# A change to a kernel

A Trainium2 kernel in raw Bass. Each change is traced through the code before it is run; then its result is given, and at the end why.

## The inputs

From the reference program:

~~~python
D_MODEL = 1024
BATCH = 1
SEQ = 512
DEPTH = 1
CHUNK = 64
NORM_EPS = 1e-6
N_HEADS_A = 4
HEAD_DIM_A = 128
KEY_DIM_A = N_HEADS_A * HEAD_DIM_A
VAL_DIM_A = N_HEADS_A * HEAD_DIM_A
CONV_WIDTH = 4
CONV_DIM = 2 * KEY_DIM_A + VAL_DIM_A
N_Q_HEADS_B = 8
N_KV_HEADS_B = 2
GQA_GROUP = N_Q_HEADS_B // N_KV_HEADS_B
HEAD_DIM_B = 64
Q_DIM_B = N_Q_HEADS_B * HEAD_DIM_B
KV_DIM_B = N_KV_HEADS_B * HEAD_DIM_B
WINDOW = 128
WINDOW_CHUNKS = WINDOW // CHUNK
IN_PROJ_WIDTHS = (CONV_DIM, VAL_DIM_A, N_HEADS_A, N_HEADS_A, Q_DIM_B, KV_DIM_B, KV_DIM_B, D_MODEL, D_MODEL)
IN_PROJ_DIM = sum(IN_PROJ_WIDTHS)
N_EXPERT_GROUPS = 4
EXPERTS_PER_GROUP = 4
N_EXPERTS = N_EXPERT_GROUPS * EXPERTS_PER_GROUP
TOP_K_IN_GROUP = 2
D_FF_EXPERT = 256
kernel_name = "hybrid_deltanet_swa_hmoe_block"
_drawn_inputs = setup_inputs
def setup_inputs(seed: int = 0) -> dict:
    key = jax.random.key(seed)
    ks = jax.random.split(key, 20)
    f32 = jnp.float32
    L = DEPTH
    def dense(k, shape, fan_in):
        return jax.random.normal(k, shape, f32) * fan_in ** -0.5
    def gain(k, shape):
        return 1.0 + 0.02 * jax.random.normal(k, shape, f32)
    dt = jnp.exp(jax.random.uniform(ks[5], (L, N_HEADS_A), f32, jnp.log(1e-3), jnp.log(1e-1)))
    return {
        "x": jax.random.normal(ks[0], (BATCH, SEQ, D_MODEL), f32),
        "norm_mix_w": gain(ks[1], (L, D_MODEL)),
        "w_in": dense(ks[2], (L, D_MODEL, IN_PROJ_DIM), D_MODEL),
        "conv_w": dense(ks[3], (L, CONV_WIDTH, CONV_DIM), CONV_WIDTH),
        "a_log": jnp.log(jax.random.uniform(ks[4], (L, N_HEADS_A), f32, 1.0, 16.0)),
        "dt_bias": dt + jnp.log(-jnp.expm1(-dt)),
        "delta_norm_w": gain(ks[6], (L, HEAD_DIM_A)),
        "sinks": 0.5 * jax.random.normal(ks[7], (L, N_Q_HEADS_B), f32),
        "w_out_a": dense(ks[8], (L, VAL_DIM_A, D_MODEL), VAL_DIM_A),
        "w_out_b": dense(ks[9], (L, Q_DIM_B, D_MODEL), Q_DIM_B),
        "w_out": dense(ks[10], (L, D_MODEL, D_MODEL), D_MODEL),
        "norm_ffn_w": gain(ks[11], (L, D_MODEL)),
        "w_router_group": dense(ks[12], (L, D_MODEL, N_EXPERT_GROUPS), D_MODEL),
        "b_router_group": 0.01 * jax.random.normal(ks[13], (L, N_EXPERT_GROUPS), f32),
        "w_router_expert": dense(ks[14], (L, D_MODEL, N_EXPERTS), D_MODEL),
        "b_router_expert": 0.01 * jax.random.normal(ks[15], (L, N_EXPERTS), f32),
        "w_gate": dense(ks[16], (L, N_EXPERTS, D_MODEL, D_FF_EXPERT), D_MODEL),
        "w_up": dense(ks[17], (L, N_EXPERTS, D_MODEL, D_FF_EXPERT), D_MODEL),
        "w_down": dense(ks[18], (L, N_EXPERTS, D_FF_EXPERT, D_MODEL), D_FF_EXPERT),
        "norm_final_w": gain(ks[19], (D_MODEL,)),
    }
def setup_inputs(seed=0):
    import zlib
    import numpy as np
    out = dict(_drawn_inputs(seed))
    spreads = {}
    factors = {'norm_mix_w': 2.678,
     'delta_norm_w': 12.297,
     'sinks': 64.0,
     'b_router_group': 54.081,
     'b_router_expert': 38.696,
     'norm_final_w': 8.067,
     'norm_ffn_w': 8.0}
    for name, (base, spread) in spreads.items():
        noise = np.random.default_rng([zlib.crc32(name.encode()), seed]).standard_normal(out[name].shape)
        drawn = base * np.exp(spread * noise) if base else spread * noise
        out[name] = __import__('jax').numpy.asarray(drawn.astype(out[name].dtype))
    for name, factor in factors.items():
        out[name] = (out[name] * factor).astype(out[name].dtype)
    return out
~~~

## The kernel

This version passes the check below. Parts that the changes do not touch are left out, as marked.

~~~python
from contextlib import ExitStack
import numpy as np
import concourse.bass as bass
from concourse import mybir
F32 = mybir.dt.float32
F32R = mybir.dt.float32r
ALU = mybir.AluOpType
ACT = mybir.ActivationFunctionType
AX = mybir.AxisListType
P = 128
D = 1024
S = 512
KT = D // P
TT = S // P
# ... lines 15 to 24 left out
NE = NG * EG
# ... lines 26 to 33 left out
C_GB = C_GA + D
U = 2048
RING = 2
# ... lines 37 to 41 left out
Z_ITEMS = KEYS_A // P
SIDE_ITEMS = 2 * (U_BRANCH - U_SIDE)
CONV_ITEMS = CONV // P
# ... lines 45 to 49 left out
KIND_G, KIND_U, KIND_D = 0, 1, 2
OVER = 2 * S // P - 1
UNITS = NE + OVER
SEQ = [0, 1, 2, 3]
# ... lines 54 to 57 left out
UH = U // 2
# ... lines 59 to 61 left out
def build(nc, a, out):
    ctx = ExitStack()
    cursor = [16512]
    def at(name, shape, dt, offset):
        return nc.alloc_sbuf_tensor_at(name, shape, dt, offset=offset)
# ... lines 67 to 72 left out
    with ctx:
        def sem(name):
            return ctx.enter_context(nc.semaphore(name))
        raw = [new(f"w_raw{i}", [P, U]) for i in range(RING)]
        whi = [new(f"w_hi{i}", [P, U], F32R) for i in range(RING)]
        wlo = [new(f"w_lo{i}", [P, U], F32R) for i in range(RING)]
        r_g = region(4 * 3 * 4 * S)
        r_h = region(4 * 2 * KT * S)
        h_hi = at("h_hi", [P, KT, S], F32R, r_h)
        h_lo = at("h_lo", [P, KT, S], F32R, r_h + 4 * KT * S)
        m_hi = at("merged_hi", [P, KT, S], F32R, r_h)
        m_lo = at("merged_lo", [P, KT, S], F32R, r_h + 4 * KT * S)
# ... lines 85 to 93 left out
        r_x = region(4 * TT * D)
        x = at("x_T", [P, TT, D], F32, r_x)
        gt = [at(f"gates_F{j}", [P, 4, S], F32, o) for j, o in enumerate((r_x, r_x + 8192, r_g + 16384, r_g))]
        r_o = region(4 * TT * D + 64)
        ob_hi = at("oB_hi", [P, 4, S], F32R, r_o)
        ob_lo = at("oB_lo", [P, 4, S], F32R, r_o + 4 * 4 * S)
        y = at("y_T", [P, TT, D], F32, r_x)
# ... lines 101 to 103 left out
        front = [at(f"row_sums{i}", [P, HA, P], F32, o) for i, o in enumerate((r_o + 8256, r_o + 10304, r_tmp, r_tmp + 2048))]
        dec_l = [at(f"decay_to_earlier{i}", [P, HA, P], F32, r_o + 12352 + 2048 * i) for i in range(2)]
        sq_kq = at("square_kq_T", [P, HA, P], F32, r_tmp + 12288)
        junk = at("square_junk", [P, D], F32, r_tmp)
        junk_f = at("square_junk_final", [P, D], F32, r_main)
# ... lines 109 to 123 left out
        pb = [at(f"probs{i}", [P, GRP, 2 * P], F32, o) for i, o in enumerate((r_x + 6144, r_tmp))]
# ... lines 125 to 139 left out
        ffn_raw = 16512
        eraw = [at(f"ew_raw{i}", [P, UH], F32, (r_g if i < 6 else r_b) + 4096 * (i % 6)) for i in range(EXPERT_RING)]
        gu_at = (r_main, ffn_raw)
        gu_hi = [at(f"gate_up_hi{i}", [P, 2, KT, FF], F32R, gu_at[i]) for i in range(2)]
        gu_lo = [at(f"gate_up_lo{i}", [P, 2, KT, FF], F32R, gu_at[i] + 16384) for i in range(2)]
        dn_hi = at("down_hi", [P, 2, D], F32R, ffn_raw + 32768)
# ... lines 146 to 152 stand in the diff
        xg = [at(f"unit_tokens{i}", [P, D], F32, r_h + 4096 * i) for i in range(2)]
        ot = [at(f"unit_out{i}", [P, D], F32, r_h + 8192 + 4096 * i) for i in range(2)]
        xs_hi = [at(f"unit_in_hi{i}", [P, KT, P], F32R, r_h + 16384 + 8192 * i) for i in range(2)]
        xs_lo = [at(f"unit_in_lo{i}", [P, KT, P], F32R, r_h + 20480 + 8192 * i) for i in range(2)]
        eg = at("gate_silu", [P, FF], F32, r_b + 8192)
        ea = [at(f"hidden_T{i}", [P, FF], F32, r_b + 9216 + 1024 * i) for i in range(2)]
        ea_hi = at("hidden_hi", [P, 2, P], F32R, r_tmp + 12288)
        ea_lo = at("hidden_lo", [P, 2, P], F32R, r_tmp + 13312)
        nfin = at("norm_final_b", [P, D], F32, r_tmp + 4096)
        nffn = at("norm_ffn_b", [P, D], F32, r_tmp + 8192)
        pair = [at(f"expert_rows{k}", [P, TT, D], F32, r_main + 16384 * k) for k in range(2)]
        out_t = at("out_T", [P, TT, D], F32, ffn_raw)
# ... lines 165 to 194 left out
        assert rt_at[0] <= r_o + 4 * TT * D + 64, rt_at[0] - r_o
# ... lines 196 to 202 left out
        invT = [at(f"inv_T{i}", [P, HA, P], F32, o) for i, o in enumerate((r_tmp + 12288, room))]
        mxs, nmx, esk, sms, den = ([at(f"{n_}{i}", [P, GRP], F32, room + 2048 + 64 * q + 32 * i) for i in range(2)]
                                   for q, n_ in enumerate(("score_max", "score_max_neg", "sink_term", "prob_sum", "prob_norm")))
        cols = new("small_cols", [P, 65])
        ssq = new("sum_squares", [P, TT])
        rst = new("rms_factor", [P, TT])
# ... lines 209 to 227 left out
        before = new("earlier_tokens", [P, P])
# ... lines 229 to 241 left out
        ridx = new("row_index", [P, UNITS + 1, 2], I32)
# ... lines 243 to 245 left out
        ps = [ctx.enter_context(nc.psum_tensor(f"bank{i}", [P, S], F32)) for i in range(8)]
        x_in = [sem(f"x_in{t}") for t in range(TT)]
        small_in = sem("small_in")
        raw_in = [sem(f"raw_in{i}") for i in range(RING)]
# ... lines 250 to 252 left out
        hi_done, lo_done = sem("w_hi_done"), sem("w_lo_done")
# ... lines 254 to 285 left out
        rows_out = sem("ffn_rows_out")
# ... lines 287 to 289 left out
        ot_out = [sem(f"unit_rows_out{i}") for i in range(2)]
# ... lines 291 to 293 left out
        xt_ps, xs_hi_done, xs_lo_done = sem("unit_in_ps"), sem("unit_in_hi_done"), sem("unit_in_lo_done")
        gu_ps, gsilu, hid_done, hidt_ps = sem("gate_up_ps"), sem("gate_silu_done"), sem("hidden_done"), sem("hidden_F_ps")
        hid_hi, hid_lo, dn_ps, ot_done = sem("hidden_hi_done"), sem("hidden_lo_done"), sem("down_ps"), sem("unit_out_done")
        pair_in = [sem(f"expert_rows_in{t}") for t in range(TT)]
        tok_added = sem("y_added")
        pool_set = sem("gpsimd_set")
        IDENT_SET, CONSTS, DIST_SET, ROUTE_CONSTS, ZERO_SET, SUB_DONE = range(1, 7)
        choice_step = sem("choice_step")
        GD_IN, ED_IN, SEL_DONE, EXPERTS_KNOWN = range(1, 5)
# ... lines 303 to 308 stand in the diff
            if u < 6:
                c0 = P * CONV_ORDER[2 * u]
                return [(r, w_in[:, :, c0:c0 + 256])]
            if u < 8:
                q = w_in[:, :, C_QB:C_QB + HB * DB].rearrange("p k (g j c) -> p k j g c", g=KVB, j=GRP)
                return [(r[:, :, 128 * i + 64 * g:128 * i + 64 * g + 64], q[:, :, 2 * (u - 6) + i, g, :])
                        for i in range(2) for g in range(KVB)]
            if u < U_BRANCH:
# ... lines 317 to 319 left out
                elif v < 2:
# ... lines 321 to 329 left out
            return [(raw[u % RING][:, :].rearrange("p (k n) -> p k n", k=4),
# ... lines 331 to 333 left out
        def raw_value(u):
            return 16 * sum(unit_dmas(v) for v in range(u % RING, u + 1, RING))
# ... lines 336 to 348 left out
        def code_units(b):
            if b < EARLY:
                return ((0, 1), (1, 3), (4, 4), (8, 4), (12, 4))[b]
            return NE + 2 * (b - EARLY), min(2, UNITS - NE - 2 * (b - EARLY))
# ... lines 353 to 359 left out
        def out_count(n_, kh, t=TT - 1):
            return (TT + 1) * n_ + (t + 2 if kh else 1)
        def wait_used(eng, v):
            if v < U_SIDE:
                eng.wait_ge(proj_ps, 2 * (v + 1))
            elif v < U_BRANCH:
                eng.wait_ge(side_ps, 2 * (v - U_SIDE + 1))
            elif v < U_OUT:
# ... lines 368 to 371 left out
        for c in range(3 * UNITS):
            if c < 4:
                owner = c // 2
            elif c >= 3 * UNITS - 2:
                owner = c - 2 * UNITS
            else:
                owner = ((c + 2) // 3, (c - 5) // 3, c // 3)[(c + 2) % 3]
            for half in range(2):
                n = 2 * c + half
                LOADS.append((owner, n % EXPERT_RING))
        LOADS = [sum(1 for o, r in LOADS[:i + 1] if r == LOADS[i][1] and (SEQ[o] < NE) == (SEQ[LOADS[i][0]] < NE))
                 for i in range(len(LOADS))]
        def down_home(u):
# ... lines 385 to 390 stand in the diff
            if kind == KIND_G:
                c = 3 * u - 2 if u > 1 else 2 * u
            elif kind == KIND_U:
                c = 3 * u if u > 1 else 2 * u + 1
            else:
                c = 3 * u + 5 if u < UNITS - 2 else 3 * UNITS - (UNITS - u)
# ... lines 397 to 400 left out
        h_rows = nc.dram_tensor("ffn_rows", (S, D), F32)
        o_rows = nc.dram_tensor("expert_rows_hbm", (2 * S, D), F32)
# ... lines 403 to 407 left out
        kv_ = lambda r: r[:, :].rearrange("p (k n) -> p k n", k=KT)
# ... lines 409 to 420 left out
        @block.sync
        def _(sp):
            for t in range(TT):
                sp.dma_start(x[:, t, :], a["x"][0, t * P:(t + 1) * P, :]).then_inc(x_in[t], 16)
            for u in range(UNITS_PRE):
                if u >= RING:
# ... lines 427 to 432 stand in the diff
                    for b in range(P // BLOCK):
                        bs = slice(BLOCK * b, BLOCK * (b + 1))
                        sp.dma_start(low_hbm[TT * HA * b:TT * HA * (b + 1), :].rearrange("c (i j) -> i c j", i=BLOCK),
                                     low[bs, :, :, bs].rearrange("p t h j -> p (t h) j")).then_inc(scratch_out, 16)
                    sp.wait_ge(scratch_out, 16 * (TT + P // BLOCK))
                    for half in range(2):
                        sp.dma_start(sub_l[64 * half:64 * half + 64, :, :].rearrange("p i j -> p (i j)"),
                                     low_hbm[:, :]).then_inc(low_in, 16)
                if u == U_SIDE + 3:
                    sp.wait_ge(pool_set, SUB_DONE)
                    for half in range(2):
                        for b in range(P // BLOCK):
                            c0 = BLOCK * b + HALF * half
                            p0 = 64 * half + TT * HA * b
                            sp.dma_start(inv_hbm[BLOCK * b:BLOCK * (b + 1), :, c0:c0 + HALF].rearrange("i c n -> c i n"),
                                         sub_x[p0:p0 + TT * HA, :, :]).then_inc(scratch_out, 16)
                    sp.wait_ge(scratch_out, 16 * (TT + 3 * (P // BLOCK)))
                    sp.wait_ge(front_done, TT)
                    sp.dma_start(inv[:, :, :, :].rearrange("p t h c -> p (t h) c"), inv_hbm[:, :, :]).then_inc(inv_in, 16)
                if u == U_SIDE + 4:
                    sp.dma_start(rw_raw[:, :, 0:NG], a["w_router_group"][0].rearrange("(k p) n -> p k n", k=KT)).then_inc(x2_in, 16)
                    sp.dma_start(rw_raw[:, :, NG:], a["w_router_expert"][0].rearrange("(k p) n -> p k n", k=KT)).then_inc(x2_in, 16)
                if u == 1:
                    sp.dma_start(ba_raw[:, :, :], w_in[:, :, C_BA:C_BA + 8]).then_inc(small_in, 16)
                    sp.dma_start(dtb[:, :], a["dt_bias"].to_broadcast([P, HA])).then_inc(small_in, 16)
                    sp.dma_start(alog[:, :], a["a_log"].to_broadcast([P, HA])).then_inc(small_in, 16)
                    sp.dma_start(sinkb[:, :], a["sinks"].to_broadcast([P, HB])).then_inc(small_in, 16)
                    sp.dma_start(brg[:, 0:NG], a["b_router_group"].to_broadcast([P, NG])).then_inc(small_in, 16)
                    sp.dma_start(brg[:, NG:], a["b_router_expert"].to_broadcast([P, NE])).then_inc(small_in, 16)
                    sp.wait_ge(pool_set, ZERO_SET)
                    for t in range(TT):
                        sp.dma_start(inv_hbm[:, HA * t:HA * (t + 1), :],
                                     sub_t[:, :, :].rearrange("p i c -> p (i c)").rearrange("p (h c) -> p h c", h=HA)).then_inc(scratch_out, 16)
            sp.wait_ge(mul_done, 16)
            sp.dma_start(y[:, :, :], a["x"][0].rearrange("(t p) d -> p t d", p=P)).then_inc(x2_in, 16)
            sp.dma_start(nfin[:, :], a["norm_final_w"].rearrange("(o d) -> o d", o=1).to_broadcast([P, D])).then_inc(x2_in, 16)
            sp.dma_start(nffn[:, :], a["norm_ffn_w"].to_broadcast([P, D])).then_inc(x2_in, 16)
            def load(kind, u):
                if SEQ[u] >= NE:
                    return
                for half in range(2):
                    slot, _, count = place(kind, u, half)
                    if count > EXPERT_RING:
                        sp.wait_ge(elo_done, count - EXPERT_RING)
                    src = (w_gate_v, w_up_v, w_down_v)[kind][SEQ[u]]
                    src = src[:, half, :] if kind == KIND_D else src[:, UH * half:UH * (half + 1)]
                    sp.dma_start(eraw[slot][:, :], src).then_inc(eraw_in[slot], 16)
            for u in range(2):
                load(KIND_G, u)
                load(KIND_U, u)
            for t in range(TT):
                if t < TT - 1:
# ... lines 485 to 491 stand in the diff
                load(KIND_U, u + 1)
            load(KIND_D, UNITS - 2)
            load(KIND_D, UNITS - 1)
            sp.wait_ge(ot_out[(UNITS - 2) % 2], 16 * ((UNITS - 2) // 2 + 1))
            sp.wait_ge(ot_out[(UNITS - 1) % 2], 16 * ((UNITS - 1) // 2 + 1))
            sp.wait_ge(gu_ps, UNITS)
            for t in range(TT):
                for k in range(2):
                    sp.dma_start(pair[k][:, t, :], o_rows[S * k + t * P:S * k + (t + 1) * P, :]).then_inc(pair_in[t], 16)
            for t in range(TT):
                sp.wait_ge(fin_done, t + 1)
                sp.dma_start(out[0, t * P:(t + 1) * P, :], out_t[:, t, :]).then_inc(stored, 16)
            sp.wait_ge(stored, 16 * TT)
        @block.gpsimd
        def _(pool):
# ... lines 507 to 553 left out
            for j in range(BLOCK - 1):
# ... lines 555 to 557 left out
                ins = nc.gpsimd.tensor_tensor(sub_x[:, j + 1:, :], sub_x[:, j + 1:, :], sub_t[:, j + 1:, :], ALU.subtract)
# ... lines 559 to 562 left out
            def fetch(u):
# ... lines 564 to 567 left out
                nc.gpsimd.indirect_dma_start(
                    out=xg[u % 2][:, :], out_offset=None, in_=h_rows[:, :],
                    in_offset=bass.IndirectOffsetOnAxis(ap=ridx[:, c, 1:2], axis=0),
                    bounds_check=S - 1, oob_is_err=False).then_inc(xg_in[u % 2], 16)
            def load_extra(kind, u):
                if u >= UNITS or SEQ[u] < NE:
                    return
                x_ = SEQ[u] - NE
                pool.wait_ge(choice_step, EXPERTS_KNOWN)
                for half in range(2):
                    slot, _, count = place(kind, u, half)
                    pool.wait_ge(elo_done, count - EXPERT_RING)
                    c = 2 * (kind == KIND_D) + half
                    nc.gpsimd.indirect_dma_start(
                        out=eraw[slot][:, :], out_offset=None, in_=weight_rows[kind],
                        in_offset=bass.IndirectOffsetOnAxis(ap=wix[:, x_, c:c + 1], axis=0),
# ... lines 584 to 589 stand in the diff
                    bounds_check=2 * S - 1, oob_is_err=False).then_inc(ot_out[u % 2], 16)
            pool.wait_ge(rows_out, 16 * TT)
            for u in range(4):
                fetch(u)
            for u in range(UNITS):
                if u + 4 < UNITS:
                    fetch(u + 4)
# ... lines 597 to 601 left out
        def _(act):
# ... lines 603 to 607 left out
            def split_hi(u):
                act.wait_ge(raw_in[u % RING], raw_value(u))
                if u >= RING:
                    wait_used(act, u - RING)
                act.activation(whi[u % RING][:, :], raw[u % RING][:, :], ACT.Copy).then_inc(hi_done, 1)
            act.dma_start(rows[0:8, :], a["norm_mix_w"][0].rearrange("(k p) -> k p", p=P)).then_inc(rows_in, 16)
            act.dma_start(rows[8:56, :], a["conv_w"][0].rearrange("j (i p) -> (j i) p", p=P)).then_inc(rows_in, 16)
            act.dma_start(rows[56:57, :], a["delta_norm_w"]).then_inc(rows_in, 16)
            act.dma_start(rows[57:65, :], a["norm_ffn_w"][0].rearrange("(k p) -> k p", p=P)).then_inc(rows_in, 16)
            act.wait_ge(fills_set, 1)
            link(act.activation(warm[:, :], epsb[:, :], ACT.Sqrt))
            for t in range(TT):
# ... lines 620 to 629 stand in the diff
            act.wait_ge(small_in, 96)
            act.activation(ba_hi[:, :, :], ba_raw[:, :, :], ACT.Copy).then_inc(ba_hi_done, 1)
            split_hi(1)
            def conv_silu(i):
                act.wait_ge(conv_done, i + 1)
                act.activation(fm[:, CONV_ORDER[i], :], cacc[i % 2][:, :], ACT.Silu).then_inc(silu_done, 1)
            def square_sums(q):
# ... lines 637 to 644 left out
            def decay_exps(t):
                act.wait_ge(dec_in, t + 1)
                act.activation(dec_l[t % 2][:, :, :], dec_l[t % 2][:, :, :], ACT.Exp, scale=-1.0).then_inc(dec_done, 1)
                act.activation(kq[:, t, :, :], kq[:, t, :, :], ACT.Exp).then_inc(dec_done, 1)
                act.activation(front[t][:, :, :], bank4(2 + t % 2), ACT.Exp).then_inc(dec_done, 1)
            for i in range(ITEMS):
                act.wait_ge(proj_ps, i + 1)
                if i < CONV_ITEMS:
# ... lines 653 to 655 left out
                    act.activation(xpad[i % 2][:, 3:3 + S], ps[i % 2][:, :], ACT.Copy).then_inc(proj_evac, 1)
                elif i < 16:
                    act.activation(qb[:, i - 12, :], ps[i % 2][:, :], ACT.Copy).then_inc(proj_evac, 1)
                elif i == 16:
                    act.activation(kb[:, :], ps[i % 2][:, :], ACT.Copy).then_inc(proj_evac, 1)
                else:
                    act.activation(v_f[:, :], ps[i % 2][:, :], ACT.Copy).then_inc(proj_evac, 1)
# ... lines 663 to 666 left out
                if i == 4:
# ... lines 668 to 671 left out
                    link(act.activation(ga3[:, :, :], ga2[:, :, :], ACT.Exp, scale=-1.0))
# ... lines 673 to 683 left out
            act.activation(vb[:, :, :], bank4(4), ACT.Copy).then_inc(vb_done, 1)
            def side_copy(f):
                act.wait_ge(side_ps, f + 1)
                if f < Z_ITEMS:
                    dst = fm[:, CONV_ITEMS + f, :]
                else:
                    dst = gt[(f - Z_ITEMS) // 4][:, (f - Z_ITEMS) % 4, :]
                act.activation(dst, side_bank(f)[:, :], ACT.Copy).then_inc(side_evac, 1)
# ... lines 692 to 700 left out
            for a_ in range(2 * TT):
                m, g = a_ // 2, a_ % 2
                if m:
# ... lines 704 to 706 left out
                    act.activation(pt[:, 0, :, :], bank4(2), ACT.Copy).then_inc(pt_prev, 1)
# ... lines 708 to 710 left out
                act.activation(pt[:, 1, :, :], bank4(3), ACT.Copy).then_inc(pt_cur, 1)
# ... lines 712 to 717 left out
                if g == 1:
                    act.wait_ge(obt_ps, m + 1)
                    act.activation(ob_hi[:, :, m * P:(m + 1) * P], bank4(5), ACT.Copy).then_inc(ob_hi_done, 1)
# ... lines 721 to 730 left out
            def inv_turned(n_):
                act.wait_ge(turn_ps, n_ + 1)
                act.activation(invT[n_ % 2][:, :, :], bank4(2), ACT.Copy).then_inc(turned, 1)
            def low_inv(c):
                act.wait_ge(lx_ps, c + 1)
                act.activation(d_x[:, :, :], bank4(2), ACT.Copy).then_inc(lx_done, 1)
            def gated_hi(m):
                act.wait_ge(oaf_done, m + 1)
                act.activation(oa_hi[:, :, m * P:(m + 1) * P], d_of[:, :, :], ACT.Copy).then_inc(oa_hi_done, 1)
# ... lines 740 to 744 left out
            for m in range(TT):
# ... lines 746 to 750 left out
                act.activation(d_vn[:, :, :], bank4(6), ACT.Copy).then_inc(vn_done, 1)
# ... lines 752 to 771 left out
            for j in range(4):
                act.activation(gt[j][:, :, :], gt[j][:, :, :], ACT.Sigmoid).then_inc(sg_done, 1)
                for r in range(2):
                    act.wait_ge(mul_done, 4 * j + 3 + r)
                    act.activation(m_hi[:, 2 * j + r, :], mrg[:, r, :], ACT.Copy).then_inc(mg_hi, 1)
# ... lines 777 to 779 left out
            def split_expert(kind, u):
                if kind == KIND_D:
                    if u == UNITS - 1:
                        act.wait_ge(gu_ps, u)
                    elif u:
                        act.wait_ge(dn_ps, u)
                    dst = [down_home(u)[0][:, h, :] for h in range(2)]
                else:
                    if u >= 2:
                        act.wait_ge(gu_ps, u - 1)
                    dst = halves(gu_hi[u % 2], kind)
                for half in range(2):
                    slot, arrived, _ = place(kind, u, half)
                    act.wait_ge(raw_sem(u, slot), arrived)
                    act.activation(dst[half], eraw[slot][:, :], ACT.Copy).then_inc(ehi_done, 1)
            for t in range(TT):
# ... lines 796 to 800 left out
                act.activation(hf[0][:, :, t * P:(t + 1) * P], bank4(4 + t % 3), ACT.Copy).then_inc(hf_act, 1)
            def last_features(half):
                for k in range(4):
                    ins = act.activation(last_f[:, 4 * half + k, :], hf[half][:, k, S - P:], ACT.Copy,
                                         scale=cols[:, 57 + 4 * half + k:58 + 4 * half + k])
                return ins
            act.wait_ge(lo_done, split_count(UNITS_PRE - 1))
            act.wait_ge(hf_act, TT)
            last_features(0)
            for t in range(TT):
                act.wait_ge(y_done, 4 + t + 1)
                if t:
                    act.wait_ge(ssq2, t)
                act.activation(junk_m[:, :], y[:, t, :], ACT.Square, accum_out=ssq[:, t:t + 1]).then_inc(ssq2, 1)
                act.wait_ge(ssq2, t + 1)
                act.activation(rst[:, t:t + 1], ssq[:, t:t + 1], ACT.Sqrt, scale=1.0 / D, bias=epsb[:, :]).then_inc(rms_root, 1)
            act.wait_ge(hf_dve, TT)
            last_features(1).then_inc(hf_act, 1)
# ... lines 819 to 825 stand in the diff
            act.wait_ge(choice_step, ED_IN)
            act.activation(dif[:, :], dif[:, :], ACT.Exp).then_inc(choice_exp, 1)
            split_expert(KIND_G, 1)
            split_expert(KIND_U, 1)
            def split_in_hi(u):
                act.wait_ge(xt_ps, u + 1)
                if u >= 2:
                    act.wait_ge(gu_ps, u - 1)
                for h in range(2):
                    act.activation(xs_hi[u % 2][:, 4 * h:4 * h + 4, :], bank4(turn_bank_of(u, h)), ACT.Copy).then_inc(xs_hi_done, 1)
            def unit_out(u):
# ... lines 837 to 844 stand in the diff
                if u:
                    act.wait_ge(gu_ps, u)
                    if u >= 2:
                        act.wait_ge(hid_done, u - 1)
# ... lines 849 to 855 stand in the diff
                if u:
                    if u < UNITS:
                        split_expert(KIND_D, u - 1)
                    act.wait_ge(hidt_ps, u)
                    act.activation(ea_hi[:, :, :], hid_bank(u - 1), ACT.Copy).then_inc(hid_hi, 1)
                if u == UNITS - 1:
# ... lines 862 to 867 stand in the diff
                act.wait_ge(tok_added, t + 1)
                if t:
                    act.wait_ge(ssq2, TT + t)
                act.activation(junk[:, :], y[:, t, :], ACT.Square, accum_out=ssq[:, t:t + 1]).then_inc(ssq2, 1)
                act.wait_ge(ssq2, TT + t + 1)
                act.activation(rst[:, t:t + 1], ssq[:, t:t + 1], ACT.Sqrt, scale=1.0 / D, bias=epsb[:, :]).then_inc(rms_root, 1)
        @block.vector
        def _(dve):
# ... lines 876 to 880 left out
            def split_lo(u):
                s = u % RING
                dve.wait_ge(hi_done, split_count(u))
                dve.tensor_tensor(wlo[s][:, :], raw[s][:, :], whi[s][:, :].bitcast(F32), ALU.subtract).then_inc(lo_done, 1)
            dve.memset(epsb[:, :], EPS).then_inc(fills_set, 1)
            for i in range(EG):
                dve.memset(prio[:, i:i + 1], float(EG - i))
            for t in range(TT):
                if t == 2:
                    dve.wait_ge(rows_ps, 1)
                    dve.tensor_copy(cols[:, :], ps[7][:, 0:65]).then_inc(cols_done, 1)
# ... lines 892 to 902 stand in the diff
            dve.wait_ge(hi_done, split_count(0))
            dve.tensor_tensor(kv_(wlo[0])[:, :, P:], kv_(raw[0])[:, :, P:], kv_(whi[0])[:, :, P:].bitcast(F32),
                              ALU.subtract).then_inc(lo_done, 1)
            for i in range(2):
                dve.memset(xpad[i][:, 0:3], 0.0).then_inc(fills_set, 1)
            dve.wait_ge(ba_hi_done, 1)
            dve.tensor_tensor(ba_lo[:, :, :], ba_raw[:, :, :], ba_hi[:, :, :].bitcast(F32), ALU.subtract).then_inc(ba_lo_done, 1)
# ... lines 910 to 937 left out
            def decay_args(t):
                dve.wait_ge(row_ps, t + 1)
                for h in range(HA):
                    dve.scalar_tensor_tensor(dec_l[t % 2][:, h, :], bank4(2 + t % 2)[:, h, :], gT[:, t, h:h + 1], late[:, :],
                                             ALU.subtract, ALU.add)
                for h in range(HA):
                    ins = dve.scalar_tensor_tensor(kq[:, t, h, :], bank4(2 + t % 2)[:, h, :], gT[:, t, h:h + 1], negm[:, :],
                                                   ALU.subtract, ALU.add)
# ... lines 946 to 959 left out
            for i in range(ITEMS):
# ... lines 961 to 967 left out
                if i == 6:
# ... lines 969 to 971 left out
                    dve.tensor_tensor(gsum[:, 1, :], gsum[:, 2, :], gsum[:, 0, :], ALU.subtract).then_inc(gsum_sub, 1)
# ... lines 973 to 1024 left out
            def score_max(a_):
# ... lines 1026 to 1039 left out
                dve.tensor_tensor(esk[v][:, :], sinkb[:, heads], mxs[v][:, :], ALU.subtract).then_inc(max_done, 1)
            def out_lo(m):
                dve.wait_ge(ob_hi_done, m + 1)
                ts = slice(m * P, (m + 1) * P)
                dve.tensor_tensor(ob_lo[:, :, ts], bank4(5), ob_hi[:, :, ts].bitcast(F32), ALU.subtract).then_inc(ob_lo_done, 1)
# ... lines 1045 to 1084 left out
            def gated_lo(m):
                dve.wait_ge(oa_hi_done, m + 1)
                ts = slice(m * P, (m + 1) * P)
                dve.tensor_tensor(oa_lo[:, :, ts], d_of[:, :, :], oa_hi[:, :, ts].bitcast(F32), ALU.subtract).then_inc(oa_lo_done, 1)
# ... lines 1089 to 1134 left out
            for j in range(4):
# ... lines 1136 to 1148 left out
                for r in range(2):
                    dve.wait_ge(mg_hi, 2 * j + r + 1)
                    dve.tensor_tensor(m_lo[:, 2 * j + r, :], mrg[:, r, :], m_hi[:, 2 * j + r, :].bitcast(F32),
                                      ALU.subtract).then_inc(mg_lo, 1)
                split_lo(U_BRANCH + 2 + j)
            split_lo(UNITS_PRE - 2)
            def split_expert_lo(kind, u):
                for half in range(2):
                    slot, _, count = place(kind, u, half)
                    dve.wait_ge(ehi_done, count)
                    if kind == KIND_D:
                        dst, hi = down_home(u)[1][:, half, :], down_home(u)[0][:, half, :]
                    else:
                        dst, hi = halves(gu_lo[u % 2], kind)[half], halves(gu_hi[u % 2], kind)[half]
                    dve.tensor_tensor(dst, eraw[slot][:, :], hi.bitcast(F32), ALU.subtract).then_inc(elo_done, 1)
# ... lines 1164 to 1177 left out
            def residual(n_, t):
                dve.wait_ge(out_used, out_count(n_, 1, t))
                o = y[:, t, 512 * n_:512 * (n_ + 1)]
                dve.tensor_tensor(o, o, ps[4 * (1 - n_) + t][:, :], ALU.add).then_inc(y_done, 1)
            def ffn_root(t):
                dve.wait_ge(rms_root, t + 1)
# ... lines 1184 to 1190 stand in the diff
                dve.tensor_copy(hf[1][:, :, t * P:(t + 1) * P], bank4(4 + (TT + t) % 3)).then_inc(hf_dve, 1)
            for t in range(TT):
                residual(0, t)
            split_lo(UNITS_PRE - 1)
            split_expert_lo(KIND_G, 0)
            split_expert_lo(KIND_U, 0)
            residual(1, 0)
            for t in range(1, TT):
                residual(1, t)
                residual_features(t - 1)
# ... lines 1201 to 1209 stand in the diff
                link(dve.tensor_tensor(key, key, bc_mid(prio[:, :], TT), ALU.mult))
                link(dve.tensor_reduce(kmx[:, :], key, AX.X, ALU.max))
                link(dve.tensor_tensor(oh, key, bc_last(kmx[:, :], EG), ALU.is_equal))
            def over_experts(ap):
                return ap.unsqueeze(3).broadcast_to([P, TT, NG, EG])
            def over_groups(ap):
                return ap.unsqueeze(2).broadcast_to([P, TT, NG, EG])
            dve.wait_ge(lg_ps, TT)
            for t in range(TT):
                ins = dve.scalar_tensor_tensor(lg[:, t, :], ps[7][:, (NG + NE) * t:(NG + NE) * (t + 1)], rst[:, t:t + 1],
# ... lines 1220 to 1223 left out
            dve.tensor_tensor(gex[:, :, :], gl, bc_last(gmx[:, :], NG), ALU.subtract).then_inc(choice_step, 1)
# ... lines 1225 to 1232 left out
            dve.tensor_tensor(dif[:, :], m2[:, :], m1[:, :], ALU.subtract).then_inc(choice_step, 1)
# ... lines 1234 to 1258 left out
            def row_ids(b):
                u0, n_u = code_units(b)
                dve.wait_ge(ids_ps, b + 1)
                codes = code_bank(b)[:, 3 * u0:3 * (u0 + n_u)].rearrange("p (u c) -> p u c", c=3)
                link(dve.tensor_scalar(idf[:, 0:n_u, :], codes[:, :, 0:2], -float(P), EMPTY, ALU.mult, ALU.add))
                dve.tensor_tensor(ridx[:, u0:u0 + n_u, :], idf[:, 0:n_u, :], codes[:, :, 2:3].broadcast_to([P, n_u, 2]),
# ... lines 1265 to 1272 stand in the diff
            row_ids(2)
            one_hots(4)
            row_ids(3)
            dve.wait_ge(choice_exp, GD_OUT)
            link(dve.tensor_reduce(gsm[:, :], gex[:, :, :], AX.X, ALU.add))
            link(dve.reciprocal(gp[:, :], gsm[:, :]))
# ... lines 1279 to 1283 left out
            row_ids(4)
            split_expert_lo(KIND_G, 1)
            def split_in_lo(u):
                for h in range(2):
                    dve.wait_ge(xs_hi_done, 2 * u + h + 1)
                    ins = dve.tensor_tensor(xs_lo[u % 2][:, 4 * h:4 * h + 4, :], bank4(turn_bank_of(u, h)),
                                            xs_hi[u % 2][:, 4 * h:4 * h + 4, :].bitcast(F32), ALU.subtract)
                ins.then_inc(xs_lo_done, 1)
            def extra_units():
# ... lines 1293 to 1301 left out
                link(dve.tensor_tensor(obase[:, :], ends[:, :], ovn[:, :], ALU.subtract))
# ... lines 1303 to 1309 left out
                link(dve.tensor_tensor(zf[:, :, :], bc_mid(dpos[:, :], OVER), bc_last(slot_c[:, :], 2 * TT), ALU.subtract))
# ... lines 1311 to 1315 left out
            for u in range(UNITS + 1):
# ... lines 1317 to 1321 left out
                if 0 < u < UNITS - 1:
                    split_expert_lo(KIND_G, u + 1)
                if u + 1 < UNITS:
# ... lines 1325 to 1327 left out
                if u:
                    if u < UNITS:
                        split_expert_lo(KIND_D, u - 1)
                    dve.wait_ge(hid_hi, u)
                    dve.tensor_tensor(ea_lo[:, :, :], hid_bank(u - 1), ea_hi[:, :, :].bitcast(F32),
                                      ALU.subtract).then_inc(hid_lo, 1)
                if u == UNITS - 1:
                    split_expert_lo(KIND_D, u)
                if 0 < u < UNITS - 1:
                    split_expert_lo(KIND_U, u + 1)
                if 1 <= u <= 4:
                    row_ids(EARLY + u - 1)
                    if u < 4:
                        one_hots(EARLY + u)
            def add_experts(t):
                dve.wait_ge(pair_in[t], 32)
# ... lines 1344 to 1349 stand in the diff
                dve.scalar_tensor_tensor(out_t[:, t, :], y[:, t, :], rst[:, t:t + 1], nfin[:, :],
                                         ALU.mult, ALU.mult).then_inc(fin_done, 1)
            add_experts(0)
            for t in range(1, TT):
                add_experts(t)
                final_norm(t - 1)
            final_norm(TT - 1)
        @block.tensor
        def _(pe):
            def three(out_ap, lhs_hi, lhs_lo, rhs_hi, rhs_lo, first, last):
                pe.matmul(out_ap, lhs_hi, rhs_hi, start=first, stop=False)
                pe.matmul(out_ap, lhs_hi, rhs_lo, start=False, stop=False)
                return pe.matmul(out_ap, lhs_lo, rhs_hi, start=False, stop=last)
# ... lines 1363 to 1405 left out
                                    start=True, stop=True)
                ins.then_inc(kq_ps if q else kk_ps, 1)
            for i in range(ITEMS):
                u, half = i // 2, i % 2
                hi = whi[u % RING][:, :].rearrange("p (k n) -> p k n", k=KT)
                lo = wlo[u % RING][:, :].rearrange("p (k n) -> p k n", k=KT)
# ... lines 1412 to 1424 stand in the diff
                        g_all = gdt[:, :, :].rearrange("p t h -> p (t h)")
                        pe.matmul(ps[5][:, 0:16], tri[:, :], g_all, start=True, stop=True)
                        pe.matmul(ps[5][:, 16:32], ones[:, :], g_all, start=True, stop=True).then_inc(gsum_ps, 1)
                    wh, wl = (w[:, k, 128 * half:128 * half + 128] for w in (hi, lo))
                    ins = three(bank[:, :], wh, wl, h_hi[:, k, :], h_lo[:, k, :], k == 0, k == KT - 1)
                ins.then_inc(proj_ps, 1)
# ... lines 1431 to 1460 left out
            def side(steps):
                for _ in range(steps):
# ... lines 1463 to 1465 left out
                    hi, lo = kv_(whi[u % RING]), kv_(wlo[u % RING])
                    cs = slice(P * (f % 2), P * (f % 2 + 1))
                    if k == 0:
                        pe.wait_ge(lo_done, split_count(u))
                        if f >= 2:
                            pe.wait_ge(side_evac, f - 1)
                    ins = three(side_bank(f)[:, :], hi[:, k, cs], lo[:, k, cs], h_hi[:, k, :], h_lo[:, k, :],
# ... lines 1473 to 1565 left out
            for m in range(TT):
# ... lines 1567 to 1586 left out
                src = d_r if m else d_v[0]
                for h in range(HA):
                    ins = pe.matmul(bank4(6)[:, h, :], invT[m % 2][:, h, :], src[:, h, :], start=True, stop=True)
# ... lines 1590 to 1624 left out
            for j in range(4):
                u = U_BRANCH + j
                hi, lo = kv_(whi[u % RING]), kv_(wlo[u % RING])
                pe.wait_ge(lo_done, split_count(u))
                for r in range(4):
# ... lines 1630 to 1637 left out
                    for k in range(4):
                        kk = k + (4 if r < 2 else 0)
                        ins = three(branch_bank(j, r)[:, :], hi[:, kk, cs], lo[:, kk, cs], xh[:, k, :], xl[:, k, :],
                                    k == 0, k == 3)
                    ins.then_inc(mg_ps, 1)
            def residual_turn(half, t):
# ... lines 1644 to 1647 left out
                elif q >= 3:
# ... lines 1649 to 1665 left out
            for n_ in range(2):
                for kh in range(2):
                    u = U_OUT + 2 * n_ + kh
                    hi, lo = (w[u % RING][:, :].rearrange("p (k n) -> p k n", k=4) for w in (whi, wlo))
                    pe.wait_ge(lo_done, split_count(u))
# ... lines 1671 to 1673 left out
                    for t in range(TT):
                        ts = slice(t * P, (t + 1) * P)
                        for k in range(4):
                            kk = 4 * kh + k
                            ins = three(ps[4 * (1 - n_) + t][:, :], m_hi[:, kk, ts], m_lo[:, kk, ts], hi[:, k, :], lo[:, k, :],
# ... lines 1679 to 1727 left out
            def unit_in(u):
# ... lines 1729 to 1731 left out
                elif u:
                    pe.wait_ge(xs_lo_done, u)
# ... lines 1734 to 1737 left out
            def gate_up(u, ks):
                b = u % 2
                for k in ks:
                    ins = three(ps[b][:, :], xs_hi[b][:, k, :], xs_lo[b][:, k, :], gu_hi[b][:, :, k, :], gu_lo[b][:, :, k, :],
                                k == 0, k == KT - 1)
                if ks[-1] == KT - 1:
                    ins.then_inc(gu_ps, 1)
            def hidden_f(u):
                pe.wait_ge(hid_done, u + 1)
                for f in range(2):
                    ins = pe.transpose(hid_bank(u)[:, f, :], ea[u % 2][:, P * f:P * (f + 1)], ident[:, :])
                ins.then_inc(hidt_ps, 1)
# ... lines 1750 to 1762 stand in the diff
            for u in range(UNITS):
                if u + 1 < UNITS:
                    unit_in(u + 1)
                if 1 <= u <= 4:
                    row_codes(EARLY + u - 1)
                pe.wait_ge(elo_done, place(KIND_U, u)[2])
                pe.wait_ge(xs_lo_done, u + 1)
# ... lines 1770 to 1777 left out
            hidden_f(UNITS - 1)
            down(UNITS - 1)
# ... lines 1780 to 1782 left out
def kernel(**inputs):
# ... lines 1784 to 1791 left out
    out = nc.dram_tensor("out_y", (1, S, D), F32, kind="ExternalOutput").ap()
# ... lines 1793 to 1795 left out
~~~

## The check

Each version is built for the chip and then run in the instruction-level simulator with its race detector on. The run must end, and the outputs must be finite and agree with the reference within bounds. A version can fail by a data race, a semaphore race, a deadlock, NaN or inf, wrong values, a read of memory that it has not written, or a refusal by the build. The simulator fills memory that was never written with NaN and refuses most reads of bytes that still belong to an earlier tile. The race detector takes semaphore waits and drains, with what follows from them, as order. Queue order serves between TensorE's matmuls and transposes, except in the row-tile case below; on another engine it does not order a compute instruction's write after an earlier compute instruction's read, whatever the distance. It also counts as data races, when nothing orders them, two engines on one PSUM bank and 32-partition quadrant, reads included; two matmuls from different row tiles of one tiling mode into one bank and quadrant; and two Pool instructions in which different Q7 cores both read or both write the same 16 partitions, the cores being counted from each operand's start partition. A wait on an engine's compute instruction covers its earlier compute instructions. Most reads of SBUF or PSUM bytes last written under another tensor's name are refused, padding included.

## Change 1, to the kernel above

~~~diff
--- before.py
+++ after.py
@@ -146,7 +146,7 @@
         dn_lo = at("down_lo", [P, 2, D], F32R, ffn_raw + 40960)
         dn_hi_end = at("down_hi_last", [P, 2, D], F32R, gu_at[UNITS % 2])
         dn_lo_end = at("down_lo_last", [P, 2, D], F32R, gu_at[UNITS % 2] + 16384)
-        tx = at("ffn_in_T", [P, TT, D], F32, r_h)
+        tx = [at(f"ffn_in_T{t}", [P, D], F32, r_h + o) for t, o in enumerate((0, 4096, 16384, 12288))]
         hf = [at(f"residual_F{i}", [P, 4, S], F32, o) for i, o in enumerate((r_o, r_b + 8192))]
         junk_m = at("square_junk_ffn", [P, D], F32, ffn_raw + 8192)
         last_f = at("last_rows_F", [P, KT, P], F32, ffn_raw + 12288)
@@ -303,6 +303,8 @@
         choice_exp = sem("choice_exp")
         ROW_SCALED, GD_OUT, ED_OUT = range(1, 4)
         fin_done, stored = sem("final_done"), sem("stored")
+        first_in, first_hi, first_lo = sem("w_first_rows_in"), sem("w_first_rows_hi"), sem("w_first_rows_lo")
+        half_out = sem("last_out_second_half")
         w_in = a["w_in"][0].rearrange("(k p) n -> p k n", p=P)
         def unit_sources(u):
             r = raw[u % RING][:, :].rearrange("p (k n) -> p k n", k=KT)
@@ -385,6 +387,8 @@
             return (dn_hi_end, dn_lo_end) if u == UNITS - 1 else (dn_hi, dn_lo)
         def turn_bank_of(u, h):
             return (5, 4)[h] if u == 1 else 2 + h
+        def down_banks(u):
+            return (2, 3) if u == UNITS - 1 else (5, 6)
         def raw_sem(u, slot):
             return eraw_in[slot] if SEQ[u] < NE else extra_in[slot // 2]
         def place(kind, u, half=1):
@@ -427,6 +431,9 @@
                     sp.wait_ge(hi_done, split_count(u - RING))
                     sp.wait_ge(lo_done, split_count(u - RING))
                 for dst, src in unit_sources(u):
+                    if u == 0:
+                        sp.dma_start(dst[:, 0:KT // 2, :], src[:, 0:KT // 2, :]).then_inc(first_in, 16)
+                        dst, src = dst[:, KT // 2:, :], src[:, KT // 2:, :]
                     sp.dma_start(dst, src).then_inc(raw_in[u % RING], 16)
                 if u == U_SIDE - 1:
                     sp.wait_ge(low_done, TT)
@@ -485,7 +492,7 @@
                     sp.wait_ge(t_scaled, t + 1)
                 else:
                     sp.wait_ge(choice_exp, ROW_SCALED)
-                sp.dma_start(h_rows[t * P:(t + 1) * P, :], tx[:, t, :]).then_inc(rows_out, 16)
+                sp.dma_start(h_rows[t * P:(t + 1) * P, :], tx[t][:, :]).then_inc(rows_out, 16)
             for u in range(1, UNITS - 1):
                 load(KIND_G, u + 1)
                 load(KIND_D, u - 1)
@@ -584,6 +591,8 @@
                         bounds_check=2 * P * NE - 1, oob_is_err=False).then_inc(extra_in[slot // 2], 16)
             def spread(u):
                 pool.wait_ge(ot_done, u + 1)
+                if u == UNITS - 1:
+                    pool.wait_ge(half_out, 1)
                 nc.gpsimd.indirect_dma_start(
                     out=o_rows[:, :], out_offset=bass.IndirectOffsetOnAxis(ap=ridx[:, SEQ[u], 0:1], axis=0),
                     in_=ot[u % 2][:, :], in_offset=None,
@@ -620,10 +629,13 @@
                 act.wait_ge(x_in[t], 16)
                 link(act.activation(junk[:, :], x[:, t, :], ACT.Square, accum_out=ssq[:, t:t + 1]))
                 act.activation(rst[:, t:t + 1], ssq[:, t:t + 1], ACT.Sqrt, scale=1.0 / D, bias=epsb[:, :]).then_inc(ssq_done, 1)
-            act.wait_ge(raw_in[0], raw_value(0))
-            act.activation(kv_(whi[0])[:, :, 0:P], kv_(raw[0])[:, :, 0:P], ACT.Copy).then_inc(hi_done, 1)
+            act.wait_ge(first_in, 16)
+            act.activation(kv_(whi[0])[:, 0:KT // 2, 0:P], kv_(raw[0])[:, 0:KT // 2, 0:P], ACT.Copy).then_inc(first_hi, 1)
             act.wait_ge(cols_done, 1)
             for k in range(KT):
+                if k == KT // 2:
+                    act.wait_ge(raw_in[0], raw_value(0))
+                    act.activation(kv_(whi[0])[:, KT // 2:, 0:P], kv_(raw[0])[:, KT // 2:, 0:P], ACT.Copy).then_inc(hi_done, 1)
                 act.wait_ge(ht_ps, k + 1)
                 act.activation(h_hi[:, k, :], ps[k][:, :], ACT.Copy, scale=cols[:, k:k + 1]).then_inc(ht_hi, 1)
             act.activation(kv_(whi[0])[:, :, P:], kv_(raw[0])[:, :, P:], ACT.Copy).then_inc(hi_done, 1)
@@ -819,7 +831,7 @@
             act.wait_ge(ffn_rooted, TT)
             act.wait_ge(tt_ps, 2 * TT + 1)
             for h in range(2):
-                ins = act.activation(tx[:, TT - 1, S * h:S * (h + 1)], ps[2 + h][:, :], ACT.Copy, scale=rst[:, TT - 1:TT])
+                ins = act.activation(tx[TT - 1][:, S * h:S * (h + 1)], ps[2 + h][:, :], ACT.Copy, scale=rst[:, TT - 1:TT])
             ins.then_inc(choice_exp, 1)
             act.wait_ge(choice_step, GD_IN)
             act.activation(gex[:, :, :], gex[:, :, :], ACT.Exp).then_inc(choice_exp, 1)
@@ -837,8 +849,8 @@
                 act.wait_ge(dn_ps, u + 1)
                 if u >= 2:
                     act.wait_ge(ot_out[u % 2], 16 * (u // 2))
-                for h in range(2):
-                    ins = act.activation(ot[u % 2][:, S * h:S * (h + 1)], ps[5 + h][:, :], ACT.Copy)
+                for h in range(1 if u == UNITS - 1 else 2):
+                    ins = act.activation(ot[u % 2][:, S * h:S * (h + 1)], ps[down_banks(u)[h]][:, :], ACT.Copy)
                 ins.then_inc(ot_done, 1)
             split_in_hi(0)
             for u in range(UNITS + 1):
@@ -849,7 +861,7 @@
                     act.activation(eg[:, :], ps[(u - 1) % 2][:, 0:FF], ACT.Silu).then_inc(gsilu, 1)
                 if 0 < u < UNITS - 1:
                     split_expert(KIND_G, u + 1)
-                if u >= 2:
+                if 2 <= u < UNITS:
                     unit_out(u - 2)
                 if u + 1 < UNITS:
                     split_in_hi(u + 1)
@@ -862,6 +874,7 @@
                     split_expert(KIND_D, u)
                 if 0 < u < UNITS - 1:
                     split_expert(KIND_U, u + 1)
+            unit_out(UNITS - 2)
             unit_out(UNITS - 1)
             act.activation(warm[:, :], epsb[:, :], ACT.Sqrt)
             for t in range(TT):
@@ -892,11 +905,15 @@
                 dve.wait_ge(ssq_done, t + 1)
                 link(dve.reciprocal(rst[:, t:t + 1], rst[:, t:t + 1]))
                 dve.tensor_scalar(x[:, t, :], x[:, t, :], rst[:, t:t + 1], None, ALU.mult).then_inc(x_scaled, 1)
-            dve.wait_ge(hi_done, 1)
-            dve.tensor_tensor(kv_(wlo[0])[:, :, 0:P], kv_(raw[0])[:, :, 0:P], kv_(whi[0])[:, :, 0:P].bitcast(F32),
-                              ALU.subtract).then_inc(lo_done, 1)
+            dve.wait_ge(first_hi, 1)
+            dve.tensor_tensor(kv_(wlo[0])[:, 0:KT // 2, 0:P], kv_(raw[0])[:, 0:KT // 2, 0:P],
+                              kv_(whi[0])[:, 0:KT // 2, 0:P].bitcast(F32), ALU.subtract).then_inc(first_lo, 1)
             dve.wait_ge(cols_done, 1)
             for k in range(KT):
+                if k == KT // 2:
+                    dve.wait_ge(hi_done, 1)
+                    dve.tensor_tensor(kv_(wlo[0])[:, KT // 2:, 0:P], kv_(raw[0])[:, KT // 2:, 0:P],
+                                      kv_(whi[0])[:, KT // 2:, 0:P].bitcast(F32), ALU.subtract).then_inc(lo_done, 1)
                 dve.wait_ge(ht_hi, k + 1)
                 dve.scalar_tensor_tensor(h_lo[:, k, :], ps[k][:, :], cols[:, k:k + 1],
                                          h_hi[:, k, :].bitcast(F32), ALU.mult, ALU.subtract).then_inc(ht_lo, 1)
@@ -1184,7 +1201,7 @@
                 dve.reciprocal(rst[:, t:t + 1], rst[:, t:t + 1]).then_inc(ffn_rooted, 1)
                 dve.wait_ge(ffn_rooted, t + 1)
             def ffn_norm(t):
-                dve.scalar_tensor_tensor(tx[:, t, :], y[:, t, :], rst[:, t:t + 1], nffn[:, :],
+                dve.scalar_tensor_tensor(tx[t][:, :], y[:, t, :], rst[:, t:t + 1], nffn[:, :],
                                          ALU.mult, ALU.mult).then_inc(t_scaled, 1)
             def residual_features(t):
                 dve.wait_ge(tt_ps, TT + t + 1)
@@ -1201,9 +1218,10 @@
                 if t < TT - 1:
                     ffn_root(t - 1)
                     ffn_norm(t - 1)
+                if t == TT - 2:
+                    ffn_root(t)
+                    ffn_norm(t)
             residual_features(TT - 1)
-            ffn_root(TT - 2)
-            ffn_norm(TT - 2)
             ffn_root(TT - 1)
             def one_hot(oh, v, vmax, key):
                 link(dve.tensor_tensor(key, v, bc_last(vmax, EG), ALU.is_equal))
@@ -1265,8 +1283,8 @@
                                   ALU.add).then_inc(ids_done, 1)
                 dve.wait_ge(ids_done, b + 1)
             one_hots(0)
+            row_ids(0)
             one_hots(1)
-            row_ids(0)
             one_hots(2)
             row_ids(1)
             one_hots(3)
@@ -1344,6 +1362,11 @@
                 link(dve.scalar_tensor_tensor(y[:, t, :], pair[0][:, t, :], w1[:, t:t + 1], y[:, t, :], ALU.mult, ALU.add))
                 dve.scalar_tensor_tensor(y[:, t, :], pair[1][:, t, :], w2[:, t:t + 1], y[:, t, :],
                                          ALU.mult, ALU.add).then_inc(tok_added, 1)
+            def unit_out_half(u):
+                dve.wait_ge(dn_ps, u + 1)
+                dve.wait_ge(ot_out[u % 2], 16 * (u // 2))
+                dve.tensor_copy(ot[u % 2][:, S:], ps[down_banks(u)[1]][:, :]).then_inc(half_out, 1)
+            unit_out_half(UNITS - 1)
             def final_norm(t):
                 dve.wait_ge(rms_root, TT + t + 1)
                 link(dve.reciprocal(rst[:, t:t + 1], rst[:, t:t + 1]))
@@ -1412,13 +1435,15 @@
                 if i:
                     pe.wait_ge(lo_done, split_count(u))
                 else:
-                    pe.wait_ge(lo_done, 1)
+                    pe.wait_ge(first_lo, 1)
                     pe.wait_ge(pool_set, CONSTS)
                 if i >= 2:
                     pe.wait_ge(proj_evac, i - 1)
                 bank = ps[i % 2]
                 for k in range(KT):
                     if i == 0:
+                        if k == KT // 2:
+                            pe.wait_ge(lo_done, 1)
                         pe.wait_ge(ht_lo, k + 1)
                     if i == 6 and k == 2:
                         pe.wait_ge(gates_done, 2)
@@ -1750,13 +1775,15 @@
             def down(u):
                 pe.wait_ge(elo_done, place(KIND_D, u)[2])
                 pe.wait_ge(hid_lo, u + 1)
-                if u:
+                if u == UNITS - 1:
+                    pe.wait_ge(xs_lo_done, UNITS)
+                elif u:
                     pe.wait_ge(ot_done, u)
                 w_hi, w_lo = down_home(u)
                 for n_ in range(2):
                     ns = slice(S * n_, S * (n_ + 1))
                     for f in range(2):
-                        ins = three(ps[5 + n_][:, :], ea_hi[:, f, :], ea_lo[:, f, :], w_hi[:, f, ns], w_lo[:, f, ns],
+                        ins = three(ps[down_banks(u)[n_]][:, :], ea_hi[:, f, :], ea_lo[:, f, :], w_hi[:, f, ns], w_lo[:, f, ns],
                                     f == 0, f == 1)
                 ins.then_inc(dn_ps, 1)
             unit_in(0)
~~~

### Trace

**Step 1. The hunks in order.**
- `tx` becomes four tensors at `r_h` + 0, 4096, 16384, 12288. Only row block 2 moves, from 8192.
- Four semaphores are added: `first_in`, `first_hi`, `first_lo`, `half_out`.
- `down_banks(u)` gives (2, 3) for u = 22 and (5, 6) otherwise. UNITS = 16 + 7 = 23.
- SP loads unit 0 as two DMAs and reads `tx[t]`.
- Pool `spread(22)` also waits on `half_out`.
- ACT and DVE split columns 0:P of weight 0 in two k halves.
- `unit_out(22)` copies one half on ACT. `unit_out(21)` moves behind the loop.
- DVE runs `ffn_root(2)` and `ffn_norm(2)` at t = 2, `row_ids(0)` before `one_hots(1)`, and the new `unit_out_half(22)`.
- PE waits on `first_lo`, then `lo_done` at k = 4. `down(22)` uses banks 2, 3 and waits on `xs_lo_done` instead of `ot_done`.

**Step 2. The moved `tx[2]` against the merged data.** `m_hi` fills `r_h`..+16384 and `m_lo` +16384..+32768, with 2048 bytes per k. `tx[2]` therefore lies on `m_lo` k = 0, 1. The DVE now writes it before `residual(1, 3)`, while PE may still run n_ = 1, kh = 1, t = 3. Does that matmul read those bytes? It reads `kk = 4 * kh + k`, so 4..7 only. The kk 0..3 readers stand in the kh = 0 pass, issued before. `residual(1, 2)` waits for `out_used` at 5 + 2 + 2 = 9, and a wait on a PE instruction covers earlier ones. The Trainium skill's TensorE page also has matmuls completing in program order. The old place, kk 4, 5 of `m_hi`, would have collided with that t = 3 matmul; the new one does not. `tx[0]` and `tx[1]` lie on `m_hi` kk 0..3, and `tx[3]` on kk 6, 7, as before.

**Step 3. The counts of the moved norm.** `ffn_root(2)` waits for `rms_root` 3. ACT produces it after `y_done` 7, which `residual(1, 2)` supplies, so nothing later on the DVE is needed. The chain from `y_done` through ACT to `rms_root` also orders the DVE's own read of `y[:, 2, :]`. `ffn_rooted` still rises in the order 0, 1, 2, 3, and `t_scaled` reaches 3 at block 2, where SP waits for 3. No cycle forms.

**Step 4. `tx[2]` against its next tenant.** `xs_hi[0]` is at `r_h` + 16384, 8·128·4 = 4096 bytes: exactly the same bytes. Can ACT overwrite them while the DMA to `h_rows` still reads? `split_in_hi(0)` waits for `xt_ps` 1, the transpose of the gathered rows. The gathers follow `pool.wait_ge(rows_out, 16 * TT)`, the full count of all four stores. The `xg_in` wait in `unit_in` is in lines left out; the transpose needs it already for its data. `ot[0]` at 8192 is now overlaid by merged data whose readers finished much earlier.

**Step 5. The load of unit 0.** `unit_sources(0)` returns one pair of shape [P, 8, 256]. The first DMA covers k 0..3 and posts 16 on `first_in`; the rebound pair covers 4..7 and posts 16 on `raw_in[0]`, one DMA as `raw_value(0)` expects. ACT waits for `first_in`, writes `whi[0]` k 0..3, then at k = 4 waits for `raw_in[0]` and writes k 4..7. The later copy of columns P: reads both halves after both waits. `hi_done` still goes 1, then 2.

**Step 6. DVE and PE at the start.** DVE waits for `first_hi` 1 and writes `wlo[0]` k 0..3, then at k = 4 waits for `hi_done` 1, writes k 4..7 and posts `lo_done` 1. PE k = 0..3 stands behind `first_lo` and k = 4..7 behind `lo_done` 1; item 1 needs `lo_done` 2. Possible cycle at k = 4: ACT needs only a DMA and `ht_ps`, DVE needs only ACT, and PE needs only DVE. The x transposes precede item 0. For reuse at u = 2, SP waits for `hi_done` and `lo_done` of unit 0, and these cover the earlier half instructions, each engine's wait covering what came before.

**Step 7. `down(22)` in banks 2 and 3.** Their last users are the transposes of `unit_in(22)`, read by `split_in_hi(22)` and `split_in_lo(22)`. `xs_lo_done` 23 comes from the DVE's second read, which itself waited for `xs_hi_done` 46; both engines' reads are covered. The bank of `hid_bank(22)` is in a line left out, but `hid_lo` 23 follows ACT's and DVE's reads of it anyway. The dropped wait `ot_done` 22 guarded banks 5, 6, which `down(22)` no longer writes.

**Step 8. The removed order in ACT's last trip.** Formerly `unit_out(21)` waited for `dn_ps` 22 before `ea_hi` was rewritten at u = 23. Is `down(21)` still done reading `ea_hi`? ACT waits for `hidt_ps` 23, raised by `hidden_f(22)` in the PE tail. That tail holds only unit 22, so `down(21)` was issued before, and the wait covers it. `ea_lo` follows through `hid_hi` 23.

**Step 9. The `unit_out` calls.** The loop gives 0..20 for u = 2..22; then come 21 and 22. Unit 21 waits for `ot_out[1]` 160, from ten earlier units; unit 22 for `ot_out[0]` 176, from eleven. ACT copies ps[2] to columns 0:512 and DVE ps[3] to 512:1024: separate banks, separate bytes, fp32 from PSUM to SBUF, legal. Both wait for `dn_ps` 23. `spread(22)` waits for `ot_done` 23 and `half_out` 1, so the 192 increment comes after both waits for 176.

**Step 10. Could the tail stall?** `unit_out(21)` now needs `hidt_ps` 23 first. That needs `hid_done` 23 and gate/up of unit 22, whose weights and rows were consumed at or before trip 22, ahead of the old `unit_out(21)` too. Pool's `spread(21)` is therefore not in front of anything that is needed. DVE posts `hid_lo` 23 before it waits for `dn_ps` 23. SP's end counts, 176 for slot 1 and 192 for slot 0, agree.

**Step 11. The `row_ids(0)` swap.** Batch 0 is unit 0 alone. `row_ids(0)` waits for `ids_ps` 1, which should need `one_hots(0)` only; the bodies of `one_hots` and `row_codes` are left out. If one-hot buffers alternate, `one_hots(2)` still follows `row_ids(0)`, and `one_hots(3)` follows `row_ids(1)`. `idf` reuse is behind the wait on `ids_done`. The swap removes overlap with batch 1 rather than adding any.

**Step 12. Weighing.** No printed line gives a fault. The riskiest new access is the early write of `tx[2]` over `m_lo`, closed by `residual`'s wait on `out_used` and by kh = 1 reading only kk 4..7. Next is `down(22)` in banks 2, 3, closed by `pe.wait_ge(xs_lo_done, UNITS)`. What remains open is the unseen wait in `row_codes` and unseen tenants of `r_h`. The forecast is that the version passes.

Verdict before the run: it passes the check (chance of passing: 87 in 100).

### Result

The version passed the check.

## Why change 1 passed

A near version failed with a semaphore race:

~~~text
SemaphoreRace: DVE (I-3970) increments semaphore 237:unit_out_done from 23 to 24 and is not ordered after Pool (I-1248)'s wait for it >= 22, which can be met by Activation (I-2430) (incremented it to 22) and also by this update: on hardware the wait may pass after either.
~~~

From that version to this one:

~~~diff
--- before.py
+++ after.py
@@ -305,4 +305,5 @@
         fin_done, stored = sem("final_done"), sem("stored")
         first_in, first_hi, first_lo = sem("w_first_rows_in"), sem("w_first_rows_hi"), sem("w_first_rows_lo")
+        half_out = sem("last_out_second_half")
         w_in = a["w_in"][0].rearrange("(k p) n -> p k n", p=P)
         def unit_sources(u):
@@ -590,5 +591,7 @@
                         bounds_check=2 * P * NE - 1, oob_is_err=False).then_inc(extra_in[slot // 2], 16)
             def spread(u):
-                pool.wait_ge(ot_done, u + 2 if u == UNITS - 1 else u + 1)
+                pool.wait_ge(ot_done, u + 1)
+                if u == UNITS - 1:
+                    pool.wait_ge(half_out, 1)
                 nc.gpsimd.indirect_dma_start(
                     out=o_rows[:, :], out_offset=bass.IndirectOffsetOnAxis(ap=ridx[:, SEQ[u], 0:1], axis=0),
@@ -1363,5 +1366,5 @@
                 dve.wait_ge(dn_ps, u + 1)
                 dve.wait_ge(ot_out[u % 2], 16 * (u // 2))
-                dve.tensor_copy(ot[u % 2][:, S:], ps[down_banks(u)[1]][:, :]).then_inc(ot_done, 1)
+                dve.tensor_copy(ot[u % 2][:, S:], ps[down_banks(u)[1]][:, :]).then_inc(half_out, 1)
             unit_out_half(UNITS - 1)
             def final_norm(t):
~~~

The easiest place to break was the last unit's output, now written by two engines: ACT copies `ps[2]` into columns 0:512 of `ot[0]`, and DVE copies `ps[3]` into columns 512:1024. `spread(22)` must wait for both. Here DVE posts to its own semaphore, `.then_inc(half_out, 1)`, and Pool adds `pool.wait_ge(half_out, 1)` beside `pool.wait_ge(ot_done, u + 1)`. So `ot_done` has ACT as its only incrementer and `half_out` has DVE as its only one.

In the near version DVE incremented `ot_done` and Pool waited for 24. `unit_out_half(22)` waits only for `dn_ps` 23 and `ot_out[0]` 176, that is, for spreads of even units up to 20. Nothing orders it after Pool's wait in `spread(21)` for `ot_done` >= 22. The message names exactly that: a wait for >= 22, met by Activation's increment to 22 and also by DVE's update, which the run showed going from 23 to 24. Nor is it ordered after ACT's increment to 22, as `down(22)` no longer waits for `ot_done` 22. Were the DVE increment to land while ACT stood at 21, `spread(21)` could start before `ot[1]` was written. That interleaving is not run. The deciding rule is that an increment which a wait did not count, but which could meet it, must be ordered after that wait or after the increments that the wait counted; the message names the missing order after the wait, and the check lists a semaphore race among the failures.

On a chip. No chip run of this version is shown, and a pass in the simulator leaves that open.

The trace in hindsight. The forecast was right. Step 9 decided it: `spread(22)` "waits for `ot_done` 23 and `half_out` 1", with the two halves in separate banks and bytes. It did not ask what a shared semaphore would do to `spread(21)`'s wait for 22, which is the risk the near version met; its counts hold. Step 12 ranked the early write of `tx[2]` first; steps 2 to 4 close that soundly: bytes 16384 to 20480 are `m_lo` k 0 and 1, and the kh = 1 pass reads kk 4 to 7. Step 4 (`xg_in`), step 7 (`hid_bank`), step 10 (`hid_done`) and step 11 (`one_hots`, `row_codes`) rest partly on left-out lines; the pass settles those doubts for the simulator's check only.

To carry over. When a change splits one engine's result over two engines, check every wait on the shared semaphore, earlier units' waits included: for each wait that is meant to be met without it but that its increment could meet, the new incrementer must be ordered after the wait or after the increments that the wait counts, or else post to a semaphore of its own.
